# A change to a kernel

A Trainium2 kernel in Tile. Each change is traced through the code before it is run; then its result is given, and at the end why.

## The inputs

From the reference program:

~~~python
D_MODEL = 2048
BATCH = 1
SEQ = 256
DEPTH = 2
N_A_LAYERS = DEPTH // 2
N_B_LAYERS = DEPTH - N_A_LAYERS
CHUNK = 128
A_EXPAND = 2
A_WIDTH = A_EXPAND * D_MODEL
A_GROUPS = 8
A_GROUP_DIM = A_WIDTH // A_GROUPS
B_HEADS = 16
B_HEAD_DIM = D_MODEL // B_HEADS
B_WIDTH = B_HEADS * B_HEAD_DIM
Q_BLOCK = 128
DN_ALPHA = (2.0 * DEPTH) ** 0.25
DN_BETA = (8.0 * DEPTH) ** -0.25
LN_EPS = 1e-5
kernel_name = "yoco_gmlp_stickbreaking_deepnorm"
_drawn_inputs = setup_inputs
def setup_inputs(seed: int = 0) -> dict:
    key = jax.random.key(seed)
    ks = jax.random.split(key, 16)
    f32 = jnp.float32
    x = jax.random.normal(ks[0], (BATCH, SEQ, D_MODEL), f32)
    a_w_in = jax.random.normal(ks[1], (N_A_LAYERS, D_MODEL, 3 * A_WIDTH), f32) * D_MODEL ** -0.5
    a_b_in = 0.02 * jax.random.normal(ks[2], (N_A_LAYERS, 3 * A_WIDTH), f32)
    a_vln_g = 1.0 + 0.02 * jax.random.normal(ks[3], (N_A_LAYERS, A_WIDTH), f32)
    a_vln_b = 0.02 * jax.random.normal(ks[4], (N_A_LAYERS, A_WIDTH), f32)
    a_w_s = jax.random.normal(ks[5], (N_A_LAYERS, A_GROUPS, CHUNK, CHUNK), f32) * CHUNK ** -0.5
    a_b_s = 1.0 + 0.02 * jax.random.normal(ks[6], (N_A_LAYERS, A_GROUPS, CHUNK), f32)
    a_w_out = jax.random.normal(ks[7], (N_A_LAYERS, A_WIDTH, D_MODEL), f32) * (A_WIDTH ** -0.5 * DN_BETA)
    kv_w = jax.random.normal(ks[8], (D_MODEL, 2 * B_WIDTH), f32) * D_MODEL ** -0.5
    b_w_in = jax.random.normal(ks[9], (N_B_LAYERS, D_MODEL, 2 * B_WIDTH), f32) * D_MODEL ** -0.5
    b_w_out = jax.random.normal(ks[10], (N_B_LAYERS, B_WIDTH, D_MODEL), f32) * (B_WIDTH ** -0.5 * DN_BETA)
    ln_g = 1.0 + 0.02 * jax.random.normal(ks[11], (DEPTH, D_MODEL), f32)
    ln_b = 0.02 * jax.random.normal(ks[12], (DEPTH, D_MODEL), f32)
    return {"x": x, "a_w_in": a_w_in, "a_b_in": a_b_in, "a_vln_g": a_vln_g, "a_vln_b": a_vln_b,
            "a_w_s": a_w_s, "a_b_s": a_b_s, "a_w_out": a_w_out, "kv_w": kv_w,
            "b_w_in": b_w_in, "b_w_out": b_w_out, "ln_g": ln_g, "ln_b": ln_b}
def setup_inputs(seed=0):
    import zlib
    import numpy as np
    out = dict(_drawn_inputs(seed))
    spreads = {}
    factors = {'a_b_in': 8.0, 'a_vln_g': 8.0, 'a_vln_b': 8.0, 'a_b_s': 8.0}
    for name, (base, spread) in spreads.items():
        noise = np.random.default_rng([zlib.crc32(name.encode()), seed]).standard_normal(out[name].shape)
        drawn = base * np.exp(spread * noise) if base else spread * noise
        out[name] = __import__('jax').numpy.asarray(drawn.astype(out[name].dtype))
    for name, factor in factors.items():
        out[name] = (out[name] * factor).astype(out[name].dtype)
    return out
~~~

## The kernel

This version passes the check below.

~~~python
from contextlib import ExitStack
from itertools import zip_longest
import concourse.bass as bass
import concourse.tile as tile
from concourse import mybir
from concourse.masks import make_identity
from concourse._compat import with_exitstack
F32 = mybir.dt.float32
F32R = mybir.dt.float32r
AF = mybir.ActivationFunctionType
ALU = mybir.AluOpType
PSUM = bass.MemoryType.PSUM
P = 128
D = 2048
S = 256
NTOK = S // P
AW = 4096
G = 8
NT = 512
KD = D // P
KA = AW // P
HEADS = 16
HPT = NT // P
ALPHA = 4.0 ** 0.25
EPS = 1e-5
SCALE = float(P) ** -0.5
CK = 2
WB = 5
HPINS = {6: (0, 1)}
TAIL = 7
HEAD = 7
ACT_M = (1, 3)
PINS = {4: (0, 1), 5: (2, 3)}
WARM = 5
@with_exitstack
def trunk_kernel(ctx, tc, x, xT, w_in, b_in, vln_g, vln_b, w_sT, b_sT, w_out, kv_w, bw_in, bw_out, ln_g, ln_b, ln_gT, ln_bT, out):
    nc = tc.nc
    lead = ctx.enter_context(tc.tile_pool(name="lead", bufs=1))
    wraw = ctx.enter_context(tc.tile_pool(name="wraw", bufs=4))
    wspl = ctx.enter_context(tc.tile_pool(name="wspl", bufs=WB))
    big = ctx.enter_context(tc.tile_pool(name="big", bufs=26))
    bcp = ctx.enter_context(tc.tile_pool(name="bcp", bufs=3))
    const = ctx.enter_context(tc.tile_pool(name="const", bufs=1))
    small = ctx.enter_context(tc.tile_pool(name="small", bufs=4))
    ps_acc = ctx.enter_context(tc.tile_pool(name="ps_acc", bufs=4, space=PSUM))
    ps_aux = ctx.enter_context(tc.tile_pool(name="ps_aux", bufs=4, space=PSUM))
    uid = [0]
    def nm(s):
        uid[0] += 1
        return f"{s}_{uid[0]}"
    def big_tile(shape, dt, s):
        return big.tile(shape, dt, tag="big", name=nm(s))
    def aux(s):
        return ps_aux.tile([P, NT], F32, tag="aux", name=nm(s))
    last_w = []
    def bcast(row, q=nc.gpsimd, after=None):
        t = bcp.tile([P, NT], F32, tag="bc", name=nm("bc"))
        d = q.dma_start(t, row.partition_broadcast(P))
        if after:
            order(after, d)
        return t
    def split(hi, lo, src):
        h = nc.scalar.copy(hi, src)
        return h, nc.vector.tensor_tensor(out=lo, in0=src, in1=hi.bitcast(F32), op=ALU.subtract)
    def order(*ins):
        for a, b in zip(ins, ins[1:]):
            tc.add_manual_dep(b.ins, a.ins.name,
                              mybir.DependencyInfo(mybir.DependencyClass.NoSync, mybir.DependencyReason.DATA),
                              reason="issue order")
    def mm3(acc, ah, al, bh, bl, start, stop, **kw):
        first = nc.tensor.matmul(acc, lhsT=ah, rhs=bh, start=start, stop=False, **kw)
        nc.tensor.matmul(acc, lhsT=ah, rhs=bl, start=False, stop=False, **kw)
        nc.tensor.matmul(acc, lhsT=al, rhs=bh, start=False, stop=stop, **kw)
        return first
    lead.tile([P, P - P // 4], F32, name="pad")
    xTh = lead.tile([P, KD, S], F32R, name="xTh")
    xTl = lead.tile([P, KD, S], F32R, name="xTl")
    ident = lead.tile([P, P], F32, name="ident")
    ntri = lead.tile([P, P], F32R, name="ntri")
    nones = lead.tile([P, P], F32R, name="nones")
    tri_f = lead.tile([P, P], F32, name="tri_f")
    make_identity(nc, ident)
    zrow = big_tile([P, 512], F32, "zrow")
    nc.vector.memset(zrow, 0.0)
    eps_t = const.tile([P, 1], F32, name="eps_t")
    nc.vector.memset(eps_t, EPS)
    lut = small.tile([P, 1], F32, tag="lut", name="lut", bufs=1)
    nc.scalar.activation(lut, eps_t, AF.Gelu_apprx_tanh)
    wz = big_tile([P, 512], F32R, "wz")
    nc.vector.tensor_copy(wz, zrow)
    warm = aux("warm")
    for i in range(WARM):
        nc.tensor.matmul(warm[:, 0:512], lhsT=wz[:, 0:P], rhs=wz, start=(i == 0), stop=(i == WARM - 1))
    def load_chunk(wv, c, col0, spill=False, ahead=None):
        r = wraw.tile([P, CK, NT], F32, tag="raw", name=nm("raw"))
        src = wv[:, c * CK : (c + 1) * CK, col0 : col0 + NT]
        if not ahead:
            last_w[:] = [nc.sync.dma_start(r, src)]
        if spill:
            wh, wl = big_tile([P, CK, NT], F32R, "wh"), big_tile([P, CK, NT], F32R, "wl")
        else:
            wh = wspl.tile([P, CK, NT], F32R, tag="wh", name=nm("wh"))
            wl = wspl.tile([P, CK, NT], F32R, tag="wl", name=nm("wl"))
        if ahead:
            steps = []
            for j in range(CK):
                x_split = ahead(j - CK)
                nc.sync.dma_start(r[:, j, :], src[:, j, :])
                steps += [split(wh[:, j, :], wl[:, j, :], r[:, j, :]), x_split]
            for engine in zip(*steps):
                order(*engine)
        else:
            split(wh, wl, r)
        return wh, wl
    def gemm(w, col0, nk, stat, evac, tail=0, head=0, ahead=None, halves=False, cuts=1, after=None):
        w_ = NT // cuts
        accs = [ps_acc.tile([P, w_ if tok else NT], F32, tag="acc", name=nm("acc")) for tok in range(NTOK)]
        wv = w.rearrange("(k p) n -> p k n", p=P)
        nch = nk // CK
        wh, wl = [None] * nch, [None] * nch
        def load(c):
            halve = halves and c == 0
            if ahead and not halve:
                ahead(c)
            wh[c], wl[c] = load_chunk(wv, c, col0, spill=nch - tail <= c < nch - WB or c < head - WB, ahead=ahead if halve else None)
        full = [(slice(0, NT), accs[0])], [(slice(0, w_), accs[1])]
        for i in range(1, cuts):
            full[1].append((slice(i * w_, (i + 1) * w_), ps_aux.tile([P, w_], F32, tag="aux", name=nm("acc"))))
        def use(c, toks, pieces=full):
            first = None
            for j in range(CK):
                k = c * CK + j
                sh, sl = stat(k)
                for tok in toks:
                    ts = slice(tok * P, (tok + 1) * P)
                    for cs, acc in pieces[tok]:
                        m = mm3(acc, sh[:, ts], sl[:, ts], wh[c][:, j, cs], wl[c][:, j, cs],
                                start=(k == 0), stop=(k == nk - 1))
                        first = first or m
            return first
        both = list(range(NTOK))
        for c in range(head):
            if c < head - WB:
                load(c)
            else:
                with tc.issue_after(after[0][0] if c < 6 else after[1][0]):
                    load(c)
            first = use(c, [0])
            for m in HPINS.get(c, ()):
                order(after[1][1][m], first)
        for c in range(head):
            use(c, [1])
        for c in range(head, nch - tail):
            load(c)
            use(c, both)
        for c in range(nch - tail, nch):
            load(c)
            use(c, [0])
        if tail:
            pins = evac(0, accs[0]) or {}
            for cs, acc in full[1]:
                for c in range(nch - tail, nch):
                    first = use(c, [1], (None, [(cs, acc)]))
                    for t in pins.get(c - (nch - tail), ()):
                        order(t, first)
                evac(1, acc, cs)
        else:
            for tok in both:
                evac(tok, accs[tok])
    def rsqrt_var(mv, s, fill=None):
        ve = small.tile([P, 1], F32, tag="ve", name=nm("ve"))
        nc.vector.tensor_scalar(out=ve, in0=mv[:, 1:2], scalar1=EPS, scalar2=None, op0=ALU.add)
        sd = small.tile([P, 1], F32, tag="sd", name=nm("sd"))
        nc.scalar.activation(sd, ve, AF.Sqrt)
        y0 = small.tile([P, 1], F32, tag="y0", name=nm("y0"))
        fillers = fill() if fill else []
        chain = [nc.vector.reciprocal(y0, sd)]
        t = small.tile([P, 1], F32, tag="nt", name=nm("nt"))
        chain.append(nc.vector.tensor_scalar(out=t, in0=y0, scalar1=y0, scalar2=ve, op0=ALU.mult, op1=ALU.mult))
        t2 = small.tile([P, 1], F32, tag="nt2", name=nm("nt2"))
        chain.append(nc.vector.tensor_scalar(out=t2, in0=t, scalar1=-0.5, scalar2=1.5, op0=ALU.mult, op1=ALU.add))
        y1 = small.tile([P, 1], F32, tag="y1", name=nm(s))
        chain.append(nc.vector.tensor_tensor(out=y1, in0=y0, in1=t2, op=ALU.mult))
        order(*[i for pair in zip_longest(fillers, chain) for i in pair if i is not None])
        return y1, chain[-1]
    def aggregate(stats, s, fill=None):
        mv = small.tile([P, 2], F32, tag="mv", name=nm("mv"))
        nc.vector.bn_aggr(mv, stats)
        return mv, *rsqrt_var(mv, s, fill and (lambda: fill(mv)))
    def ln_apply(dst, src, mv, rstd, g, b):
        nc.vector.scalar_tensor_tensor(out=dst, in0=src, scalar=mv[:, 0:1], in1=g, op0=ALU.subtract, op1=ALU.mult)
        nc.vector.scalar_tensor_tensor(out=dst, in0=dst, scalar=rstd, in1=b, op0=ALU.mult, op1=ALU.add)
    xTv = xT.rearrange("(k p) t -> p k t", p=P)
    def load_xT(a, b, q):
        xr = big_tile([P, b - a, S], F32, "xTr")
        q.dma_start(xr, xTv[:, a:b, :])
        for i in range(a, b, 2):
            e = min(i + 2, b)
            done = split(xTh[:, i:e, :], xTl[:, i:e, :], xr[:, i - a : e - a, :])
        return done
    def xstat(k):
        return xTh[:, k, :], xTl[:, k, :]
    def x_ahead(c):
        if c < 0:
            return load_xT(c + CK, c + CK + 1, nc.scalar)
        else:
            load_xT(c * CK, (c + 1) * CK, nc.sync)
    vt = []
    vstats = const.tile([P, NTOK, G, 6], F32, name="vstats")
    for n in range(G):
        v = big_tile([P, NTOK, NT], F32, "v")
        vt.append(v)
        bias = []
        def ahead(c, n=n, bias=bias):
            if n == 0 and c < 0:
                return x_ahead(c)
            if n == 0:
                x_ahead(c)
            if c == 5:
                bias.append(bcast(b_in[AW + n * NT : AW + (n + 1) * NT], nc.sync, after=last_w[0]))
        def evac_v(tok, acc, v=v, bias=bias, n=n):
            nc.vector.tensor_tensor(out=v[:, tok, :], in0=acc, in1=bias[0], op=ALU.add)
            nc.scalar.activation(v[:, tok, :], v[:, tok, :], AF.Gelu_apprx_tanh)
            nc.vector.bn_stats(vstats[:, tok, n, :], v[:, tok, :])
        gemm(w_in, AW + n * NT, KD, xstat, evac_v, ahead=ahead, halves=n == 0)
    wsh = big_tile([P, G, P], F32R, "wsh")
    wsl = big_tile([P, G, P], F32R, "wsl")
    wsr = big_tile([P, G, P], F32, "wsr")
    nc.sync.dma_start(wsr, w_sT.rearrange("g s t -> s g t"))
    nc.gpsimd.affine_select(out=wsr, in_=wsr, pattern=[[0, G], [1, P]], base=0, channel_multiplier=-1,
                            compare_op=ALU.is_ge, fill=0.0)
    split(wsh, wsl, wsr)
    bs = const.tile([P, G], F32, name="bs")
    nc.sync.dma_start(bs, b_sT)
    vmv, vrs = [], []
    for tok in range(NTOK):
        m, r, _ = aggregate(vstats[:, tok, :, :], f"vrs{tok}")
        m2 = const.tile([P, 2], F32, name=f"vmv{tok}")
        r2 = const.tile([P, 1], F32, name=f"vrstd{tok}")
        nc.vector.tensor_copy(m2, m)
        nc.vector.tensor_copy(r2, r)
        vmv.append(m2)
        vrs.append(r2)
    zTh, zTl = [], []
    for n in range(G):
        gam = bcast(vln_g[n * NT : (n + 1) * NT])
        bet = bcast(vln_b[n * NT : (n + 1) * NT])
        v = vt[n]
        vh = big_tile([P, NTOK, NT], F32R, "vh")
        vl = big_tile([P, NTOK, NT], F32R, "vl")
        for tok in range(NTOK):
            ln_apply(v[:, tok, :], v[:, tok, :], vmv[tok], vrs[tok], gam, bet)
            split(vh[:, tok, :], vl[:, tok, :], v[:, tok, :])
        u = big_tile([P, NTOK, NT], F32, "u")
        ubias = bcast(b_in[n * NT : (n + 1) * NT])
        gt = big_tile([P, NTOK, NT], F32, "g")
        gbias = bcast(b_in[2 * AW + n * NT : 2 * AW + (n + 1) * NT])
        u_last = n % 2 == 1
        def gate(tok, gt=gt, u=u):
            nc.vector.tensor_tensor(out=gt[:, tok, :], in0=gt[:, tok, :], in1=u[:, tok, :], op=ALU.mult)
        def evac_u(tok, acc, u=u, bias=ubias, vh=vh, vl=vl, n=n, last=u_last):
            nc.vector.tensor_tensor(out=u[:, tok, :], in0=acc, in1=bias, op=ALU.add)
            nc.scalar.activation(u[:, tok, :], u[:, tok, :], AF.Gelu_apprx_tanh)
            mp = aux("mix")
            mm3(mp, wsh[:, n, :], wsl[:, n, :], vh[:, tok, :], vl[:, tok, :], True, True)
            nc.vector.scalar_tensor_tensor(out=u[:, tok, :], in0=mp, scalar=bs[:, n : n + 1], in1=u[:, tok, :],
                                           op0=ALU.add, op1=ALU.mult)
            if last:
                gate(tok)
        def evac_g(tok, acc, gt=gt, bias=gbias, last=not u_last):
            nc.vector.tensor_tensor(out=gt[:, tok, :], in0=acc, in1=bias, op=ALU.add)
            nc.scalar.activation(gt[:, tok, :], gt[:, tok, :], AF.Silu)
            if last:
                gate(tok)
        parts = [(n * NT, evac_u), (2 * AW + n * NT, evac_g)]
        for col0, evac in parts[::-1] if u_last else parts:
            gemm(w_in, col0, KD, xstat, evac)
        zh = big_tile([P, HPT, S], F32R, "zh")
        zl = big_tile([P, HPT, S], F32R, "zl")
        zTh.append(zh)
        zTl.append(zl)
        for half in range(2):
            tp = aux("ztp")
            for kk in range(2):
                for tok in range(NTOK):
                    c = (2 * half + kk) * P
                    nc.tensor.transpose(out=tp[:, (kk * NTOK + tok) * P : (kk * NTOK + tok + 1) * P],
                                        in_=gt[:, tok, c : c + P], identity=ident)
            hs = slice(2 * half, 2 * half + 2)
            split(zh[:, hs, :], zl[:, hs, :], tp.rearrange("p (k t) -> p k t", k=2))
    def residual_gemm(w, nk, stat, rt, layer, finish, fill=None, cuts=1):
        groups = 3 + cuts
        stats = [small.tile([P, groups, 6], F32, tag=f"st{tok}{cuts}", name=nm("st"), bufs=1) for tok in range(NTOK)]
        gb = []
        for n in range(4):
            last = n == 3
            def evac(tok, acc, cs=slice(0, NT), n=n, last=last):
                r = rt[n][:, tok, cs]
                with tc.high_priority():
                    nc.vector.scalar_tensor_tensor(out=r, in0=r, scalar=ALPHA, in1=acc, op0=ALU.mult, op1=ALU.add)
                    if last and cuts > 1 and tok == 0:
                        for i in range(cuts):
                            nc.vector.bn_stats(stats[tok][:, n + i, :], rt[n][:, tok, i * NT // cuts : (i + 1) * NT // cuts])
                    else:
                        nc.vector.bn_stats(stats[tok][:, n + cs.start * cuts // NT, :], r)
                    if last and cs.stop == NT:
                        mv, rstd, ins = aggregate(stats[tok], "lrs", fill and (lambda mv: fill(tok, mv, gb)))
                        return finish(tok, mv, rstd, gb, ins)
            if last:
                for m in range(4):
                    cs = slice(m * NT, (m + 1) * NT)
                    lt = big_tile([P, 2, NT], F32, "lgb")
                    g, b = lt[:, 0, :], lt[:, 1, :]
                    nc.gpsimd.dma_start(g, ln_g[layer, cs].partition_broadcast(P))
                    nc.gpsimd.dma_start(b, ln_b[layer, cs].partition_broadcast(P))
                    gb.append((g, b))
            gemm(w, n * NT, nk, stat, evac, tail=TAIL if last else 0, cuts=cuts if last else 1)
        return gb
    xv = x.rearrange("(c p) n -> p c n", p=P)
    rt = []
    for n in range(4):
        r = big_tile([P, NTOK, NT], F32, "r")
        nc.gpsimd.dma_start(r, xv[:, :, n * NT : (n + 1) * NT])
        rt.append(r)
    gT = const.tile([P, KD], F32, name="gT")
    bT = const.tile([P, KD], F32, name="bT")
    nc.gpsimd.dma_start(gT, ln_gT)
    nc.gpsimd.dma_start(bT, ln_bT)
    anchor = []
    def center(tok, mv, gb, m):
        r = rt[m][:, tok, :]
        return nc.vector.scalar_tensor_tensor(out=r, in0=r, scalar=mv[:, 0:1], in1=gb[m][0], op0=ALU.subtract, op1=ALU.mult)
    def fill1(tok, mv, gb):
        return [center(tok, mv, gb, m) for m in range(1)]
    def finish1(tok, mv, rstd, gb, ins):
        last = []
        anchor.append((ins.ins, last))
        for m in range(4):
            r = rt[m][:, tok, :]
            g, b = gb[m]
            with tc.issue_after(ins.ins):
                if m in ACT_M:
                    nc.vector.tensor_scalar(out=r, in0=r, scalar1=mv[:, 0:1], scalar2=rstd, op0=ALU.subtract, op1=ALU.mult)
                else:
                    if m >= 1:
                        center(tok, mv, gb, m)
                    nc.vector.scalar_tensor_tensor(out=r, in0=r, scalar=rstd, in1=b, op0=ALU.mult, op1=ALU.add)
            tp = aux("xtp")
            for kk in range(4):
                c = slice(kk * P, (kk + 1) * P)
                t = nc.tensor.transpose(out=tp[:, c], in_=r[:, c], identity=ident)
            last.append(t)
            if m in ACT_M:
                xf = bcp.tile([P, NT], F32, tag="bc", name=nm("xf"))
                for kk in range(4):
                    c, k = slice(kk * P, (kk + 1) * P), 4 * m + kk
                    nc.scalar.activation(xf[:, c], tp[:, c], AF.Identity, scale=gT[:, k : k + 1], bias=bT[:, k : k + 1])
                tp = xf
            ks, ts = slice(4 * m, 4 * m + 4), slice(tok * P, (tok + 1) * P)
            split(xTh[:, ks, ts], xTl[:, ks, ts], tp.rearrange("p (k t) -> p k t", k=4))
        return {c: [last[m] for m in ms] for c, ms in PINS.items()}
    def zstat(k):
        return zTh[k // HPT][:, k % HPT, :], zTl[k // HPT][:, k % HPT, :]
    gb0 = residual_gemm(w_out, KA, zstat, rt, 0, finish1, fill=fill1)
    nc.vector.memset(tri_f, -1.0)
    nc.vector.tensor_copy(nones, tri_f)
    nc.gpsimd.affine_select(out=tri_f, in_=tri_f, pattern=[[-1, P]], base=0, channel_multiplier=1,
                            compare_op=ALU.is_ge, fill=0.0)
    nc.vector.tensor_copy(ntri, tri_f)
    SC = S + P
    CUMSUM = {3: 0, 5: 1}
    def padded(s):
        t = big_tile([P, 2, NT], F32R, s)
        nc.vector.tensor_copy(t[:, :, 0:P], zero)
        return t
    zero = big_tile([P, 2, P], F32, "zero")
    nc.vector.memset(zero, 0.0)
    def scratch(s, w):
        return bcp.tile([P, 2, w], F32, tag="bc", name=nm(s))
    def diag(t):
        for h in range(2):
            d = t[:, h, 0:S].rearrange("p (c w) -> p c w", w=P)
            nc.gpsimd.affine_select(out=d, in_=d, pattern=[[0, 2], [1, P]], base=-1, channel_multiplier=-1,
                                    compare_op=ALU.is_ge, fill=0.0)
    sps, wts = [], []
    kw = dict(skip_group_check=True)
    def gemm_T(w, col0, evac, hook=None):
        accs = [ps_acc.tile([P, NT], F32, tag="acc", name=nm("acc")) for _ in range(2)]
        wv = w.rearrange("(k p) n -> p k n", p=P)
        for c in range(KD // CK):
            wh, wl = load_chunk(wv, c, col0)
            first = None
            for i in range(HPT):
                o = accs[i // 2][:, (i % 2) * S : (i % 2 + 1) * S]
                for j in range(CK):
                    k = c * CK + j
                    cs = slice(i * P, (i + 1) * P)
                    m = mm3(o, wh[:, j, cs], wl[:, j, cs], xTh[:, k, :], xTl[:, k, :],
                            start=(k == 0 and i % 2 == 0), stop=(k == KD - 1), **kw)
                    first = first or m
            if hook:
                hook(c, first)
        for i in range(2):
            evac(slice(2 * i, 2 * i + 2), accs[i].rearrange("p (h t) -> p h t", h=2))
    def scores(i, qT, kT):
        (qh, ql), (kh, kl) = qT, kT
        zps = []
        sp = scratch("sp", SC)
        for hh in range(2):
            h = 2 * i + hh
            zp = aux("zp")
            mm3(zp[:, 0:S], kh[:, h, P:S], kl[:, h, P:S], qh[:, h, :], ql[:, h, :], True, False, **kw)
            mm3(zp[:, S : 2 * S], kh[:, h, 0:P], kl[:, h, 0:P], qh[:, h, :], ql[:, h, :], False, False, **kw)
            nc.scalar.activation(sp[:, hh, :], zp[:, P:NT], AF.Abs)
            zps.append(zp)
        nc.scalar.activation(sp, sp, AF.Exp, scale=-1.0)
        nc.scalar.activation(sp, sp, AF.Ln, bias=1.0)
        for hh in range(2):
            nc.vector.scalar_tensor_tensor(out=sp[:, hh, :], in0=zps[hh][:, P:NT], scalar=0.0, in1=sp[:, hh, :],
                                           op0=ALU.max, op1=ALU.add)
        diag(sp)
        return zps, sp
    def weights(zps, sp, i, after):
        sph, spl = sps
        split(sph[:, :, P:NT], spl[:, :, P:NT], sp)
        w = scratch("w", SC)
        for hh, zp in enumerate(zps):
            for s_ in (sph, spl):
                m = nc.tensor.matmul(zp[:, P:NT], lhsT=ntri, rhs=s_[:, hh, P:NT], start=False, stop=False, **kw)
                order(after, m)
            for s_ in (sph, spl):
                m = nc.tensor.matmul(zp[:, S : 2 * S], lhsT=nones, rhs=s_[:, hh, 0:S], start=False, stop=s_ is spl, **kw)
                order(after, m)
            nc.scalar.activation(w[:, hh, :], zp[:, P:NT], AF.Exp)
        diag(w)
        split(wts[i][0][:, :, P:NT], wts[i][1][:, :, P:NT], w)
    def weighted(i, v, sg, z2h, z2l):
        vh, vl = v
        wh, wl = wts[i]
        op = aux("op")
        for hh in range(2):
            h = 2 * i + hh
            hs = slice(h * P, (h + 1) * P)
            o = op[:, hh * S : (hh + 1) * S]
            mm3(o, vh[:, 0, hs], vl[:, 0, hs], wh[:, hh, S:NT], wl[:, hh, S:NT], hh == 0, False, **kw)
            mm3(o, vh[:, 1, hs], vl[:, 1, hs], wh[:, hh, 0:S], wl[:, hh, 0:S], False, hh == 1, **kw)
        z2 = scratch("z2", S)
        i2 = slice(2 * i, 2 * i + 2)
        nc.vector.tensor_tensor(out=z2, in0=op.rearrange("p (h t) -> p h t", h=2), in1=sg[:, i2, :], op=ALU.mult)
        split(z2h[:, i2, :], z2l[:, i2, :], z2)
    z2s = []
    for j in range(4):
        v = big_tile([P, NTOK, NT], F32R, "avh"), big_tile([P, NTOK, NT], F32R, "avl")
        gemm(kv_w, D + j * NT, KD, xstat, lambda tok, acc, v=v: split(v[0][:, tok, :], v[1][:, tok, :], acc),
             head=HEAD if j == 0 else 0, after=anchor)
        if j == 0:
            sps += [padded("sph"), padded("spl")]
            wts += [(padded("wth"), padded("wtl")) for _ in range(HPT // 2)]
        kT = big_tile([P, HPT, S], F32R, "kTh"), big_tile([P, HPT, S], F32R, "kTl")
        gemm_T(kv_w, j * NT, lambda i, acc, kT=kT: split(kT[0][:, i, :], kT[1][:, i, :], acc))
        qT = big_tile([P, HPT, S], F32R, "qTh"), big_tile([P, HPT, S], F32R, "qTl")
        def evac_q(i, acc, qT=qT):
            h, l = qT[0][:, i, :], qT[1][:, i, :]
            nc.scalar.mul(h, acc, SCALE)
            nc.vector.scalar_tensor_tensor(out=l, in0=acc, scalar=SCALE, in1=h.bitcast(F32), op0=ALU.mult, op1=ALU.subtract)
        gemm_T(bw_in, j * NT, evac_q)
        if j == 0:
            for m in ACT_M:
                (g, b), r = gb0[m], rt[m]
                for t, op in ((g, ALU.mult), (b, ALU.add)):
                    nc.vector.tensor_tensor(out=r, in0=r, in1=t.unsqueeze(1).to_broadcast([P, NTOK, NT]), op=op)
        pre = nc.scalar.preload_act_table_set("natural_log_exp_and_others")
        tc.keep_in_program_order(pre)
        zz = [scores(i, qT, kT) for i in range(HPT // 2)]
        def hook(c, first, zz=zz):
            if c in CUMSUM:
                weights(*zz[CUMSUM[c]], CUMSUM[c], first)
        sg = big_tile([P, HPT, S], F32, "sg")
        gemm_T(bw_in, D + j * NT, lambda i, acc, sg=sg: nc.scalar.activation(sg[:, i, :], acc, AF.Silu), hook)
        z2h, z2l = big_tile([P, HPT, S], F32R, "z2h"), big_tile([P, HPT, S], F32R, "z2l")
        z2s.append((z2h, z2l))
        for i in range(HPT // 2):
            weighted(i, v, sg, z2h, z2l)
    def z2stat(k):
        h, l = z2s[k // HPT]
        return h[:, k % HPT, :], l[:, k % HPT, :]
    ov = out.rearrange("(c p) n -> p c n", p=P)
    def fill2(tok, mv, gb):
        return [center(tok, mv, gb, m) for m in range(3)]
    def finish2(tok, mv, rstd, gb, ins):
        steps = [ins]
        for m in range(4):
            r, b = rt[m][:, tok, :], gb[m][1]
            w_ = NT // 2 if m == 3 else NT
            for c in range(0, NT, w_):
                cs = slice(c, c + w_)
                steps.append(nc.vector.scalar_tensor_tensor(out=r[:, cs], in0=r[:, cs], scalar=rstd, in1=b[:, cs],
                                                            op0=ALU.mult, op1=ALU.add))
                nc.sync.dma_start(ov[:, tok, m * NT + c : m * NT + c + w_], r[:, cs])
            if m + 3 < 4:
                steps.append(center(tok, mv, gb, m + 3))
        order(*steps)
    residual_gemm(bw_out, KD, z2stat, rt, 1, finish2, fill=fill2, cuts=2)
_INS = ["x", "xT", "w_in", "b_in", "vln_g", "vln_b", "w_sT", "b_sT", "w_out", "kv_w", "bw_in", "bw_out", "ln_g", "ln_b", "ln_gT", "ln_bT"]
def kernel(x, a_w_in, a_b_in, a_vln_g, a_vln_b, a_w_s, a_b_s, a_w_out, kv_w, b_w_in, b_w_out, ln_g, ln_b):
    import numpy as np
    import concourse.bacc as bacc
    from concourse.bass_utils import run_bass_kernel_spmd
    c = np.ascontiguousarray
    x = np.asarray(x)
    arrays = {
        "x": c(x[0]),
        "xT": c(x[0].T),
        "w_in": c(a_w_in[0]),
        "b_in": c(a_b_in[0]),
        "vln_g": c(a_vln_g[0]),
        "vln_b": c(a_vln_b[0]),
        "w_sT": c(np.asarray(a_w_s)[0].transpose(0, 2, 1)),
        "b_sT": c(np.asarray(a_b_s)[0].T),
        "w_out": c(a_w_out[0]),
        "kv_w": c(kv_w),
        "bw_in": c(b_w_in[0]),
        "bw_out": c(b_w_out[0]),
        "ln_g": c(ln_g),
        "ln_b": c(ln_b),
        "ln_gT": c(np.asarray(ln_g)[0].reshape(KD, P).T),
        "ln_bT": c(np.asarray(ln_b)[0].reshape(KD, P).T),
    }
    nc = bacc.Bacc("TRN2", target_bir_lowering=False, num_devices=1)
    args = [nc.dram_tensor(f"in_{n}", arrays[n].shape, mybir.dt.from_np(arrays[n].dtype), kind="ExternalInput").ap()
            for n in _INS]
    args.append(nc.dram_tensor("out_0", (S, D), F32, kind="ExternalOutput").ap())
    with tile.TileContext(nc, schedule_with_timeline_sim=True) as tc:
        trunk_kernel(tc, *args)
    r = run_bass_kernel_spmd(nc, [{f"in_{n}": arrays[n] for n in _INS}], core_ids=[0])
    return r.results[0]["out_0"].reshape(1, S, D)
~~~

## The check

Each version is built for the chip and then run in the instruction-level simulator with its race detector on. The run must end, and the outputs must be finite and agree with the reference within bounds. A version can fail by a data race, a semaphore race, a deadlock, NaN or inf, wrong values, a read of memory that it has not written, or a refusal by the build. The simulator fills memory that was never written with NaN and refuses most reads of bytes that still belong to an earlier tile. Tile gives a tile its slot at its first write; tiles of one tag take their slots in the order in which the code first writes them, while other ready work may be reordered; a deadlock over slots is found when the kernel is built.

## Change 1, to the kernel above

~~~diff
--- before.py
+++ after.py
@@ -32,18 +32,23 @@
 ACT_M = (1, 3)
 PINS = {4: (0, 1), 5: (2, 3)}
 WARM = 5
+NP = 2
+def plan(nk, tail=0):
+    each = (nk - 2 * NP) // CK
+    one = ["P1", "Q5", "P2", 1, "P6", 1, "P7", 1, 1, "Q3"] + [1] * (each - 4)
+    zero = [0, "Q4"] + [0] * (each - tail - 1)
+    return one + zero
 @with_exitstack
 def trunk_kernel(ctx, tc, x, xT, w_in, b_in, vln_g, vln_b, w_sT, b_sT, w_out, kv_w, bw_in, bw_out, ln_g, ln_b, ln_gT, ln_bT, out):
     nc = tc.nc
     lead = ctx.enter_context(tc.tile_pool(name="lead", bufs=1))
-    wraw = ctx.enter_context(tc.tile_pool(name="wraw", bufs=4))
+    wraw = ctx.enter_context(tc.tile_pool(name="wraw", bufs=5))
     wspl = ctx.enter_context(tc.tile_pool(name="wspl", bufs=WB))
-    big = ctx.enter_context(tc.tile_pool(name="big", bufs=26))
+    big = ctx.enter_context(tc.tile_pool(name="big", bufs=25))
     bcp = ctx.enter_context(tc.tile_pool(name="bcp", bufs=3))
     const = ctx.enter_context(tc.tile_pool(name="const", bufs=1))
     small = ctx.enter_context(tc.tile_pool(name="small", bufs=4))
-    ps_acc = ctx.enter_context(tc.tile_pool(name="ps_acc", bufs=4, space=PSUM))
-    ps_aux = ctx.enter_context(tc.tile_pool(name="ps_aux", bufs=4, space=PSUM))
+    ps = ctx.enter_context(tc.tile_pool(name="ps", bufs=8, space=PSUM))
     uid = [0]
     def nm(s):
         uid[0] += 1
@@ -51,7 +56,7 @@
     def big_tile(shape, dt, s):
         return big.tile(shape, dt, tag="big", name=nm(s))
     def aux(s):
-        return ps_aux.tile([P, NT], F32, tag="aux", name=nm(s))
+        return ps.tile([P, NT], F32, tag="ps", name=nm(s))
     last_w = []
     def bcast(row, q=nc.gpsimd, after=None):
         t = bcp.tile([P, NT], F32, tag="bc", name=nm("bc"))
@@ -114,7 +119,7 @@
         return wh, wl
     def gemm(w, col0, nk, stat, evac, tail=0, head=0, ahead=None, halves=False, cuts=1, after=None):
         w_ = NT // cuts
-        accs = [ps_acc.tile([P, w_ if tok else NT], F32, tag="acc", name=nm("acc")) for tok in range(NTOK)]
+        accs = [ps.tile([P, w_ if tok else NT], F32, tag="ps", name=nm("acc")) for tok in range(NTOK)]
         wv = w.rearrange("(k p) n -> p k n", p=P)
         nch = nk // CK
         wh, wl = [None] * nch, [None] * nch
@@ -125,7 +130,7 @@
             wh[c], wl[c] = load_chunk(wv, c, col0, spill=nch - tail <= c < nch - WB or c < head - WB, ahead=ahead if halve else None)
         full = [(slice(0, NT), accs[0])], [(slice(0, w_), accs[1])]
         for i in range(1, cuts):
-            full[1].append((slice(i * w_, (i + 1) * w_), ps_aux.tile([P, w_], F32, tag="aux", name=nm("acc"))))
+            full[1].append((slice(i * w_, (i + 1) * w_), ps.tile([P, w_], F32, tag="ps", name=nm("acc"))))
         def use(c, toks, pieces=full):
             first = None
             for j in range(CK):
@@ -167,6 +172,118 @@
         else:
             for tok in both:
                 evac(tok, accs[tok])
+    kw = dict(skip_group_check=True)
+    def a_forms(h, l, p):
+        raw = big_tile([P, 2 * p, S], F32, "ar")
+        nc.vector.tensor_tensor(out=raw, in0=h.bitcast(F32), in1=l.bitcast(F32), op=ALU.add)
+        a11, a21, a12, a22 = [raw[:, k * p : (k + 1) * p, t * P : (t + 1) * P] for k in range(2) for t in range(2)]
+        f = big_tile([P, 4, p, P], F32, "af")
+        fh, fl = big_tile([P, 4, p, P], F32R, "afh"), big_tile([P, 4, p, P], F32R, "afl")
+        for i, (a, b, op) in enumerate([(a21, a22, ALU.subtract), (f[:, 0], a11, ALU.subtract),
+                                        (a11, a21, ALU.subtract), (a12, f[:, 1], ALU.add)]):
+            nc.vector.tensor_tensor(out=f[:, i], in0=a, in1=b, op=op)
+        split(fh, fl, f)
+        return fh, fl
+    def block(w, cols, nk, stat, forms, p, plan, snap, final, tail=0):
+        wv = w.rearrange("(k p) n -> p k n", p=P)
+        b = [None] * 4
+        def bank(i):
+            if b[i] is None:
+                b[i] = ps.tile([P, NT], F32, tag="ps", name=nm("acc"))
+                return b[i], True
+            return b[i], False
+        def load(k, half, keep=False):
+            r = big_tile([P, CK, NT], F32, "sraw") if keep else wraw.tile([P, CK, NT], F32, tag="raw", name=nm("raw"))
+            nc.sync.dma_start(r[:, 0:p, :], wv[:, k : k + p, cols[half] : cols[half] + NT])
+            return r[:, 0:p, :]
+        def add(dst, src):
+            nc.vector.tensor_tensor(out=dst, in0=dst, in1=src, op=ALU.add)
+        raw = {}
+        def product(i, src, a):
+            wh = wspl.tile([P, CK, NT], F32R, tag="wh", name=nm("wh"))
+            wl = wspl.tile([P, CK, NT], F32R, tag="wl", name=nm("wl"))
+            split(wh[:, 0:p, :], wl[:, 0:p, :], src)
+            acc, new = bank(i)
+            for j in range(p):
+                ah, al = a(j)
+                mm3(acc, ah, al, wh[:, j, :], wl[:, j, :], new and j == 0, j == p - 1, **kw)
+            return acc
+        def quarter(k0, tok):
+            def a(j):
+                return tuple(t[:, tok * P : (tok + 1) * P] for t in stat(k0 + j))
+            return a
+        def form(i):
+            return lambda j: (forms[0][:, i, j, :], forms[1][:, i, j, :])
+        def P1():
+            raw["x"], raw["y"], raw["z"] = load(0, 0, keep=True), load(0, 1), load(p, 1)
+            snap("P1", product(1, raw["x"], quarter(0, 0)))
+            add(raw["x"], raw["y"])
+        def Q5():
+            snap("Q5", product(2, raw["x"], form(0)))
+            add(raw["x"], raw["z"])
+            add(raw["y"], raw["z"])
+        def P2():
+            raw["w"] = load(p, 0)
+            product(0, raw["w"], quarter(p, 0))
+        def P6():
+            snap("P6", product(1, raw["x"], form(1)))
+            add(raw["x"], raw["w"])
+        def P7():
+            snap("P7", product(1, raw["y"], form(2)))
+        def Q3():
+            product(2, raw["z"], form(3))
+        def Q4():
+            product(1, raw["x"], quarter(p, 1))
+        steps = dict(P1=P1, Q5=Q5, P2=P2, P6=P6, P7=P7, Q3=Q3, Q4=Q4)
+        left = {h: [2 * p + c * CK for c in range((nk - 2 * p) // CK)] for h in (0, 1)}
+        def use(half, k0, wh, wl, toks):
+            first = None
+            for j in range(CK):
+                k = k0 + j
+                sh, sl = stat(k)
+                for tok in toks:
+                    ts = slice(tok * P, (tok + 1) * P)
+                    acc, new = bank(2 * half + tok)
+                    m = mm3(acc, sh[:, ts], sl[:, ts], wh[:, j, :], wl[:, j, :], new, k == nk - 1, **kw)
+                    first = first or m
+            return first
+        for s in plan:
+            if isinstance(s, str):
+                steps[s]()
+                continue
+            k = left[s].pop(0)
+            wh, wl = load_chunk(wv, k // CK, cols[s])
+            use(s, k, wh, wl, (1, 0) if s else (0, 1))
+            if not left[s]:
+                for tok in range(NTOK):
+                    final(tok, s, b[2 * s + tok])
+        if tail:
+            late = []
+            for i, k in enumerate(left[0]):
+                late.append((k, *load_chunk(wv, k // CK, cols[0], spill=i < len(left[0]) - WB)))
+                use(0, *late[-1], (0,))
+            pins = final(0, 0, b[0]) or {}
+            for i, chunk in enumerate(late):
+                first = use(0, *chunk, (1,))
+                for t in pins.get(i, ()):
+                    order(t, first)
+            final(1, 0, b[1])
+        assert len(left[0]) == tail and not left[1]
+    def bias_block(w, cols, nk, stat, forms, p, plan, bias, dst, then):
+        def snap(name, acc):
+            tok, half = dict(P1=(0, 0), Q5=(1, 1), P6=(0, 1), P7=(1, 1))[name]
+            d = dst(tok, half)
+            if name == "P7":
+                nc.vector.tensor_tensor(out=d, in0=d, in1=acc, op=ALU.subtract)
+            elif name == "P6":
+                nc.vector.tensor_tensor(out=d, in0=bias[half], in1=acc, op=ALU.subtract)
+            else:
+                nc.vector.tensor_tensor(out=d, in0=acc, in1=bias[half], op=ALU.add)
+        def final(tok, half, acc):
+            d = dst(tok, half)
+            nc.vector.tensor_tensor(out=d, in0=acc, in1=bias[half] if (tok, half) == (1, 0) else d, op=ALU.add)
+            then(tok, half)
+        block(w, cols, nk, stat, forms, p, plan, snap, final)
     def rsqrt_var(mv, s, fill=None):
         ve = small.tile([P, 1], F32, tag="ve", name=nm("ve"))
         nc.vector.tensor_scalar(out=ve, in0=mv[:, 1:2], scalar1=EPS, scalar2=None, op0=ALU.add)
@@ -205,9 +322,14 @@
             return load_xT(c + CK, c + CK + 1, nc.scalar)
         else:
             load_xT(c * CK, (c + 1) * CK, nc.sync)
+    def pair_bias(*cols):
+        t = big_tile([P, 2, NT], F32, "pb")
+        for i, c in enumerate(cols):
+            nc.gpsimd.dma_start(t[:, i, :], b_in[c : c + NT].partition_broadcast(P))
+        return [t[:, i, :] for i in range(2)]
     vt = []
     vstats = const.tile([P, NTOK, G, 6], F32, name="vstats")
-    for n in range(G):
+    for n in range(2):
         v = big_tile([P, NTOK, NT], F32, "v")
         vt.append(v)
         bias = []
@@ -223,6 +345,17 @@
             nc.scalar.activation(v[:, tok, :], v[:, tok, :], AF.Gelu_apprx_tanh)
             nc.vector.bn_stats(vstats[:, tok, n, :], v[:, tok, :])
         gemm(w_in, AW + n * NT, KD, xstat, evac_v, ahead=ahead, halves=n == 0)
+    xforms = a_forms(xTh[:, 0 : 2 * NP, :], xTl[:, 0 : 2 * NP, :], NP)
+    for n in range(2, G, 2):
+        pair = [big_tile([P, NTOK, NT], F32, "v") for _ in range(2)]
+        vt += pair
+        bias = pair_bias(AW + (n + 1) * NT, AW + n * NT)
+        def v_then(tok, half, pair=pair, n=n):
+            d = pair[1 - half][:, tok, :]
+            nc.scalar.activation(d, d, AF.Gelu_apprx_tanh)
+            nc.vector.bn_stats(vstats[:, tok, n + 1 - half, :], d)
+        bias_block(w_in, (AW + (n + 1) * NT, AW + n * NT), KD, xstat, xforms, NP, plan(KD), bias,
+                   lambda tok, half, pair=pair: pair[1 - half][:, tok, :], v_then)
     wsh = big_tile([P, G, P], F32R, "wsh")
     wsl = big_tile([P, G, P], F32R, "wsl")
     wsr = big_tile([P, G, P], F32, "wsr")
@@ -252,29 +385,20 @@
             ln_apply(v[:, tok, :], v[:, tok, :], vmv[tok], vrs[tok], gam, bet)
             split(vh[:, tok, :], vl[:, tok, :], v[:, tok, :])
         u = big_tile([P, NTOK, NT], F32, "u")
-        ubias = bcast(b_in[n * NT : (n + 1) * NT])
         gt = big_tile([P, NTOK, NT], F32, "g")
-        gbias = bcast(b_in[2 * AW + n * NT : 2 * AW + (n + 1) * NT])
-        u_last = n % 2 == 1
-        def gate(tok, gt=gt, u=u):
-            nc.vector.tensor_tensor(out=gt[:, tok, :], in0=gt[:, tok, :], in1=u[:, tok, :], op=ALU.mult)
-        def evac_u(tok, acc, u=u, bias=ubias, vh=vh, vl=vl, n=n, last=u_last):
-            nc.vector.tensor_tensor(out=u[:, tok, :], in0=acc, in1=bias, op=ALU.add)
-            nc.scalar.activation(u[:, tok, :], u[:, tok, :], AF.Gelu_apprx_tanh)
-            mp = aux("mix")
-            mm3(mp, wsh[:, n, :], wsl[:, n, :], vh[:, tok, :], vl[:, tok, :], True, True)
-            nc.vector.scalar_tensor_tensor(out=u[:, tok, :], in0=mp, scalar=bs[:, n : n + 1], in1=u[:, tok, :],
-                                           op0=ALU.add, op1=ALU.mult)
-            if last:
-                gate(tok)
-        def evac_g(tok, acc, gt=gt, bias=gbias, last=not u_last):
-            nc.vector.tensor_tensor(out=gt[:, tok, :], in0=acc, in1=bias, op=ALU.add)
-            nc.scalar.activation(gt[:, tok, :], gt[:, tok, :], AF.Silu)
-            if last:
-                gate(tok)
-        parts = [(n * NT, evac_u), (2 * AW + n * NT, evac_g)]
-        for col0, evac in parts[::-1] if u_last else parts:
-            gemm(w_in, col0, KD, xstat, evac)
+        cols = (2 * AW + n * NT, n * NT)
+        def ug_then(tok, half, gt=gt, u=u, vh=vh, vl=vl, n=n):
+            if half:
+                nc.scalar.activation(u[:, tok, :], u[:, tok, :], AF.Gelu_apprx_tanh)
+                mp = aux("mix")
+                mm3(mp, wsh[:, n, :], wsl[:, n, :], vh[:, tok, :], vl[:, tok, :], True, True)
+                nc.vector.scalar_tensor_tensor(out=u[:, tok, :], in0=mp, scalar=bs[:, n : n + 1], in1=u[:, tok, :],
+                                               op0=ALU.add, op1=ALU.mult)
+            else:
+                nc.scalar.activation(gt[:, tok, :], gt[:, tok, :], AF.Silu)
+                nc.vector.tensor_tensor(out=gt[:, tok, :], in0=gt[:, tok, :], in1=u[:, tok, :], op=ALU.mult)
+        bias_block(w_in, cols, KD, xstat, xforms, NP, plan(KD), pair_bias(*cols),
+                   lambda tok, half, gt=gt, u=u: (gt, u)[half][:, tok, :], ug_then)
         zh = big_tile([P, HPT, S], F32R, "zh")
         zl = big_tile([P, HPT, S], F32R, "zl")
         zTh.append(zh)
@@ -288,16 +412,28 @@
                                         in_=gt[:, tok, c : c + P], identity=ident)
             hs = slice(2 * half, 2 * half + 2)
             split(zh[:, hs, :], zl[:, hs, :], tp.rearrange("p (k t) -> p k t", k=2))
-    def residual_gemm(w, nk, stat, rt, layer, finish, fill=None, cuts=1):
+    def residual_gemm(w, nk, stat, forms, rt, layer, finish, fill=None, cuts=1):
         groups = 3 + cuts
         stats = [small.tile([P, groups, 6], F32, tag=f"st{tok}{cuts}", name=nm("st"), bufs=1) for tok in range(NTOK)]
-        gb = []
+        gb, evacs = [], []
+        def snap(name, acc, n):
+            tok, half = dict(P1=(0, 0), Q5=(1, 1), P6=(0, 1), P7=(1, 1))[name]
+            r = rt[n + 1 - half][:, tok, :]
+            if name == "P7":
+                nc.vector.tensor_tensor(out=r, in0=r, in1=acc, op=ALU.subtract)
+            else:
+                nc.vector.scalar_tensor_tensor(out=r, in0=r, scalar=ALPHA, in1=acc, op0=ALU.mult,
+                                               op1=ALU.subtract if name == "P6" else ALU.add)
         for n in range(4):
             last = n == 3
-            def evac(tok, acc, cs=slice(0, NT), n=n, last=last):
+            paired = n < 2 or cuts == 1
+            def evac(tok, acc, cs=slice(0, NT), n=n, last=last, paired=paired):
                 r = rt[n][:, tok, cs]
                 with tc.high_priority():
-                    nc.vector.scalar_tensor_tensor(out=r, in0=r, scalar=ALPHA, in1=acc, op0=ALU.mult, op1=ALU.add)
+                    if paired and (tok, n % 2) != (1, 1):
+                        nc.vector.tensor_tensor(out=r, in0=r, in1=acc, op=ALU.add)
+                    else:
+                        nc.vector.scalar_tensor_tensor(out=r, in0=r, scalar=ALPHA, in1=acc, op0=ALU.mult, op1=ALU.add)
                     if last and cuts > 1 and tok == 0:
                         for i in range(cuts):
                             nc.vector.bn_stats(stats[tok][:, n + i, :], rt[n][:, tok, i * NT // cuts : (i + 1) * NT // cuts])
@@ -314,7 +450,15 @@
                     nc.gpsimd.dma_start(g, ln_g[layer, cs].partition_broadcast(P))
                     nc.gpsimd.dma_start(b, ln_b[layer, cs].partition_broadcast(P))
                     gb.append((g, b))
-            gemm(w, n * NT, nk, stat, evac, tail=TAIL if last else 0, cuts=cuts if last else 1)
+            if not paired:
+                gemm(w, n * NT, nk, stat, evac, tail=TAIL if last else 0, cuts=cuts if last else 1)
+            elif n % 2:
+                ends = evacs.pop(), evac
+                block(w, (n * NT, (n - 1) * NT), nk, stat, forms, NP, plan(nk, TAIL if last else 0),
+                      lambda name, acc, n=n: snap(name, acc, n - 1),
+                      lambda tok, half, acc, ends=ends: ends[1 - half](tok, acc), tail=TAIL if last else 0)
+            else:
+                evacs.append(evac)
         return gb
     xv = x.rearrange("(c p) n -> p c n", p=P)
     rt = []
@@ -361,7 +505,8 @@
         return {c: [last[m] for m in ms] for c, ms in PINS.items()}
     def zstat(k):
         return zTh[k // HPT][:, k % HPT, :], zTl[k // HPT][:, k % HPT, :]
-    gb0 = residual_gemm(w_out, KA, zstat, rt, 0, finish1, fill=fill1)
+    zforms = a_forms(zTh[0], zTl[0], NP)
+    gb0 = residual_gemm(w_out, KA, zstat, zforms, rt, 0, finish1, fill=fill1)
     nc.vector.memset(tri_f, -1.0)
     nc.vector.tensor_copy(nones, tri_f)
     nc.gpsimd.affine_select(out=tri_f, in_=tri_f, pattern=[[-1, P]], base=0, channel_multiplier=1,
@@ -383,9 +528,8 @@
             nc.gpsimd.affine_select(out=d, in_=d, pattern=[[0, 2], [1, P]], base=-1, channel_multiplier=-1,
                                     compare_op=ALU.is_ge, fill=0.0)
     sps, wts = [], []
-    kw = dict(skip_group_check=True)
     def gemm_T(w, col0, evac, hook=None):
-        accs = [ps_acc.tile([P, NT], F32, tag="acc", name=nm("acc")) for _ in range(2)]
+        accs = [ps.tile([P, NT], F32, tag="ps", name=nm("acc")) for _ in range(2)]
         wv = w.rearrange("(k p) n -> p k n", p=P)
         for c in range(KD // CK):
             wh, wl = load_chunk(wv, c, col0)
@@ -481,6 +625,8 @@
         z2s.append((z2h, z2l))
         for i in range(HPT // 2):
             weighted(i, v, sg, z2h, z2l)
+        if j == 0:
+            z2forms = a_forms(z2h, z2l, NP)
     def z2stat(k):
         h, l = z2s[k // HPT]
         return h[:, k % HPT, :], l[:, k % HPT, :]
@@ -500,7 +646,7 @@
             if m + 3 < 4:
                 steps.append(center(tok, mv, gb, m + 3))
         order(*steps)
-    residual_gemm(bw_out, KD, z2stat, rt, 1, finish2, fill=fill2, cuts=2)
+    residual_gemm(bw_out, KD, z2stat, z2forms, rt, 1, finish2, fill=fill2, cuts=2)
 _INS = ["x", "xT", "w_in", "b_in", "vln_g", "vln_b", "w_sT", "b_sT", "w_out", "kv_w", "bw_in", "bw_out", "ln_g", "ln_b", "ln_gT", "ln_bT"]
 def kernel(x, a_w_in, a_b_in, a_vln_g, a_vln_b, a_w_s, a_b_s, a_w_out, kv_w, b_w_in, b_w_out, ln_g, ln_b):
     import numpy as np
~~~

### Trace

1. The diff, hunk by hunk.
 - `NP = 2` and `plan` are new. They give the step order of a paired-column product.
 - Pools: `wraw` goes from 4 to 5 slots and `big` from 26 to 25. `ps_acc` (4) and `ps_aux` (4) become one pool `ps` with 8 slots, tag "ps".
 - `aux`, the `gemm` accumulators and the `gemm_T` accumulators move to tag "ps".
 - `a_forms` is new: raw, f, fh and fl, all tag "big".
 - `block` is new: four banks, one kept "sraw" from `big`, the rest from `wraw`.
 - `bias_block` and `pair_bias` (one big tile) are new. The v loop becomes n = 0, 1 by `gemm`, then pairs 2, 4, 6.
 - The u and g gemms become one block per n.
 - `residual_gemm` takes `forms`, pairs n = 0,1 always, and 2,3 when `cuts == 1`.
 - `zforms` is built before layer 0's residual gemm, `z2forms` after j == 0.

2. Is the seven-product algebra right? Let x = B11, y = B12, z = B22, w = B21, with half 0 as column 1.
 - The forms are f0 = a21-a22, f1 = f0-a11, f2 = a11-a21, f3 = a12+f1. The comprehension runs k outermost, then t, which gives a11, a21, a12, a22 in that order.
 - Bank 1 after P7 holds a11·B11 + f1(B11+B12+B22) + f2(B12+B22) = a21·B11 - a22(B11+B12+B22). Q4 adds a22(B11+B12+B22+B21), leaving a21·B11 + a22·B21.
 - Tok 0, half 1 is -(P1+P6)+Q5+Q3 = a11·B12 + a12·B22.
 - Tok 1, half 1 is Q5-(P1+P6+P7) = a21·B12 + a22·B22.
 - Tok 0, half 0 is P1+P2.
 All four are correct.

3. Do the in-place weight sums come in the right order? x becomes B11+B12 after P1's split and adds z after Q5. It adds w after P6, and Q4 is last. y adds z after Q5 and is read in P7. z is unmodified when Q3 reads it. Tile tracks these RAW and WAR pairs, so the order holds.

4. Do the plan counts match? For nk = 16, `each` = 6: ones 4+2 = 6, zeros 1+5 = 6, and `left` holds k = 4, 6, ..., 14, which is 6 entries. For nk = 32 with tail 7, `each` = 14: ones 4+10 = 14, zeros 1+6 = 7, leaving 7. `assert len(left[0]) == tail` holds.

5. Are start flags safe? Bank 1 starts in P1, bank 2 in Q5, bank 0 in P2, and bank 3 in the first `1` step, where toks are (1, 0). `new and j == 0` in `product`, and plain `new` in `use` for bank 3, raise start once per bank. Each accumulator covers a full bank, so a start clears no other group's bits. The last writes to banks 0 to 3 all come at k = nk-1, and every snapshot follows a complete product. The later matmuls with start=False add where the bits are set, as the Trainium skill says on PSUM accumulation.

6. Bias and residual seeds: `final` uses `bias[half]` only at (1, 0). The other three were seeded by P1, Q5 and P6. In `residual_gemm`, half 0 is odd n, and `(tok, n % 2) != (1, 1)` leaves exactly tok 1, half 0 to take ALPHA. `ends[1 - half]` picks evac n for half 0. The mapping agrees with `rt[n + 1 - half]`.

7. Space: `wraw` grows by CK·NT·4 = 4096 bytes per partition and `big` shrinks by one slot. The largest big tile is [P, 2, 512] F32 = 4096 bytes, and f is 4·2·128·4 = 4096. The total is unchanged. PSUM stays at eight slots of one bank. P1 holds y and z in `wraw`, P2 adds w, and two slots remain for chunks.

8. Big slots in the z loop, at n = 7 inside the block: zTh/zTl 14, xforms 2, wsh/wsl 2, vh/vl 2, u and gt 2, pair_bias 1, sraw 1 = 24. At n = 6: one remaining v, 12 zT tiles and the same 10 others = 23. zh and zl come after sraw, the bias and vh/vl can be released. This loop fits in 25.

9. Big slots in layer 0's residual. Live after the loop are zTh and zTl, 8 each: `zh = big_tile([P, HPT, S]...)` is 4096 bytes, one slot each, 16 in all. `rt` adds 4, giving 20. `zforms = a_forms(zTh[0], zTl[0], NP)` takes raw, f, fh, fl, reaching 24. raw and f are then released, leaving 22. Block n = 1 takes one sraw (23) and gives it back.

10. At n = 3, `if last:` runs before `block`, with `lt = big_tile([P, 2, NT], F32, "lgb")` for m in range(4). The first three make 23, 24, 25. The fourth would be number 26 with 25 slots.

11. Can anything be released for that fourth tile? Who still reads the others?
 - zT tiles 0 (k = 0..3): `quarter` in P1, P2 and Q4 of block n = 3.
 - zT tiles 1 to 7: `use` in that block for both halves, each k from 4 to 31.
 - fh and fl: Q5, P6, P7, Q3 of that block.
 - rt[0], rt[1]: `finish1` normalises all four after the last bank. rt[2], rt[3]: the block itself.
 - The three lgb tiles: `fill1` and `finish1` for m = 0, `finish1` for m = 2, and for m = 1, which is in `ACT_M`, the `tensor_tensor` ops on `gb0[m]` after the first `gemm_T` calls of j == 0.
 Every release waits on block n = 3.

12. Can block n = 3 run ahead? P1 opens with `load(0, 0, keep=True)`, a "big" tile whose first write comes after the fourth lgb's in the code. Tiles of a tag are first written in that order, so sraw waits behind lgb 4. Without sraw, P1 and Q5 cannot run. Bank 2's later chunks follow Q5 in the same accumulator, so no zT tile gets all its reads. The cycle is closed: lgb 4 waits for a release, the releases wait for the block, and the block waits for a slot after lgb 4.

13. Did the version before have the same shape? It had 16+4+4 = 24 of 26. Its four spill tiles came at c = 9 and 10, when zT tiles for k < 16 were already released. The two persistent forms and the lost slot make the difference here.

14. Layer 1: z2s 8, rt 4, z2forms 2, lgb 4 fits easily, and the forms' last reader is block n = 1. Nothing there comes earlier.

15. Weighing: algebra, plan, banks and bytes close. The slot count in step 10 holds on every schedule, because it needs 26 simultaneously live tiles before the last pair of layer 0. The forecast is a slot deadlock on tag "big", expected to be found at build.

Verdict before the run: it deadlocks (chance of passing: 5 in 100).

### Result

The version deadlocked.

~~~text
DeadlockException: Deadlock detected!
Tile lgb_960_5003 (needed by I-5004, InstDMACopy from kernel.py::450) is waiting for a slot of tag 'big' of pool 'big' (bufs=25); all of that tag's slots are held by afh_847_4382, afl_848_4383, lgb_957_4994, lgb_958_4997, lgb_959_5000, r_841_4367, r_842_4369, r_843_4371, r_844_4373, zh_340_1824, zh_411_2185, zh_482_2546, zh_553_2907, zh_624_3268, zh_695_3629, zh_766_3990, zh_837_4351, zl_341_1825, zl_412_2186, zl_483_2547, zl_554_2908, zl_625_3269, zl_696_3630, zl_767_3991, zl_838_4352.
Tile raw_985_5112 (needed by I-5113, InstDMACopy from kernel.py::103) is waiting for a slot of tag 'raw' of pool 'wraw' (bufs=5); all of that tag's slots are held by raw_962_5008, raw_963_5010, raw_970_5039, raw_974_5052, raw_980_5083.
If the tiles on a line above must be live at the same time, raise bufs= for their tag or give some of them another tag.
  line 679, in kernel: with tile.TileContext(nc, schedule_with_timeline_sim=True) as tc:
~~~

## Trying a fix

Step 10 named it, and steps 11 and 12 closed the cycle: lgb_960 is the 26th of 25 "big" tiles, before sraw. The full "raw" tag follows from that stall. The four lgb writes must come after block n = 3's tail chunks, whose predecessors release slots.

~~~diff
--- before.py
+++ after.py
@@ -429,4 +429,12 @@
             paired = n < 2 or cuts == 1
             def evac(tok, acc, cs=slice(0, NT), n=n, last=last, paired=paired):
+                if last and tok == 0:
+                    for m in range(4):
+                        ms = slice(m * NT, (m + 1) * NT)
+                        lt = big_tile([P, 2, NT], F32, "lgb")
+                        g, b = lt[:, 0, :], lt[:, 1, :]
+                        nc.gpsimd.dma_start(g, ln_g[layer, ms].partition_broadcast(P))
+                        nc.gpsimd.dma_start(b, ln_b[layer, ms].partition_broadcast(P))
+                        gb.append((g, b))
                 r = rt[n][:, tok, cs]
                 with tc.high_priority():
@@ -443,12 +451,4 @@
                         mv, rstd, ins = aggregate(stats[tok], "lrs", fill and (lambda mv: fill(tok, mv, gb)))
                         return finish(tok, mv, rstd, gb, ins)
-            if last:
-                for m in range(4):
-                    cs = slice(m * NT, (m + 1) * NT)
-                    lt = big_tile([P, 2, NT], F32, "lgb")
-                    g, b = lt[:, 0, :], lt[:, 1, :]
-                    nc.gpsimd.dma_start(g, ln_g[layer, cs].partition_broadcast(P))
-                    nc.gpsimd.dma_start(b, ln_b[layer, cs].partition_broadcast(P))
-                    gb.append((g, b))
             if not paired:
                 gemm(w, n * NT, nk, stat, evac, tail=TAIL if last else 0, cuts=cuts if last else 1)
~~~

Block n = 3 now starts with 23 tiles, sraw included. Before the tail, sraw, both forms and the eight zT tiles for k below 16 lose their last readers, leaving 12; four spill tiles and four lgb tiles make 20. Layer 1 also reaches tok 0 first and fits. The remaining risk is a fault hidden behind this one, such as the shared "ps" order between finish1's transposes and the head gemm; no cycle appears there. Chance of passing: 83 in 100.

The patched version passed the check.

The run confirms the build and the check's bounds; it was not run on a chip. The patch cures the fault. The cause's "must come after block n = 3's tail chunks" is too strong: by the slot order a place after `sraw`'s first write is enough, such as just before the tail loop in `block`. Given up is the early code position of the loads, also in layer 1, where step 14 found room; that half was not tested alone.

## Why change 1 failed

The check's own rule decides: tiles of one tag are first written in code order. A preload may wait for a release only if the work that brings the release needs no later tile of that tag. Before the change, layer 0's last `gemm` took its early chunks from `wraw` and `wspl`; its first "big" tiles were the spills, by which point z tiles had been released.

On a chip. The build stops while the instructions are being ordered, so no program exists and nothing reaches a chip.

On a chip. The build stops while the instructions are being ordered, so no program exists and nothing reaches a chip.

The trace in hindsight. The trace's forecast was right, and steps 9 to 12 decided it. Step 13's statement that "The two persistent forms and the lost slot make the difference" is incomplete, since it leaves out `sraw`: with 26 slots the four `lgb` would fit and `sraw` would be the 27th tile, so restoring the slot alone would still block P1 (not run). The trace did not predict the `raw` line, although step 7 counted its five tiles: y, z, w and "two slots remain for chunks". The patched version's pass, with the algebra and plan untouched, supports steps 2 to 6.

To carry over. When a change adds tiles to a shared tag or takes slots from it, count every tile live at each point where preloads are written early, including the next first-written tile of that tag which the releasing work itself needs. If the sum passes `bufs`, check whether enough releases can happen without that queued tile.
